# A change to a kernel

A Trainium2 kernel in Tile. Each change is traced through the code before it is run; then its result is given, and at the end why.

## The inputs

From the reference program:

~~~python
D_MODEL = 1024
BATCH = 1
SEQ = 512
DEPTH = 1
GRID_W = 64
HEAD_DIM_A = 128
N_Q_HEADS_A = 8
N_KV_HEADS_A = 2
ROPE_THETA = 10000.0
Q_BLOCK = 128
HEAD_DIM_B = 64
N_HEADS_PER_DIL = 4
DIL_PAIRS = ((128, 1), (512, 4), (2048, 16))
N_HEADS_B = N_HEADS_PER_DIL * len(DIL_PAIRS)
BAND_BLOCK = 64
N_REL_BUCKETS = 32
REL_MAX_DIST = 1024
D_FF = 4 * D_MODEL
D_PLE = 256
NORM_EPS = 1e-6
NEG_INF = -1e30
SPLIT_SIZES = (
    N_Q_HEADS_A * HEAD_DIM_A,
    N_KV_HEADS_A * HEAD_DIM_A,
    N_KV_HEADS_A * HEAD_DIM_A,
    N_HEADS_B * HEAD_DIM_B,
    N_HEADS_B * HEAD_DIM_B,
    N_HEADS_B * HEAD_DIM_B,
    D_MODEL,
    D_MODEL,
)
D_IN_PROJ = sum(SPLIT_SIZES)
MEM_LEN = 256
RET_HEADS = 4
RET_HEAD_DIM = 128
RET_WIDTH = RET_HEADS * RET_HEAD_DIM
DIFF_HEADS = 4
DIFF_HALF_DIM = 64
DIFF_V_DIM = 2 * DIFF_HALF_DIM
DIFF_WIDTH = DIFF_HEADS * DIFF_V_DIM
MIX_WIDTH = RET_WIDTH + DIFF_WIDTH
IN_COLS = 4 * RET_WIDTH + 3 * DIFF_WIDTH
MEM_HEADS = 4
D_FF_2 = 2816
EPS = 1e-6
def setup_inputs(seed=0):
    out = dict(first_inputs(seed))
    for name, value in second_inputs(seed + 1).items():
        if name != "x":
            out[name + "_2"] = value
    return out
def setup_inputs(seed=0):
    import zlib
    import numpy as np
    out = dict(_drawn_inputs(seed))
    spreads = {}
    factors = {'norm_mix_g': 6.079,
     'b_gate': 8.0,
     'q_norm_g': 8.0,
     'k_norm_g': 8.0,
     'norm_ple_g': 7.14,
     'norm_ffn1_2': 5.686,
     'ret_norm_2': 8.0,
     'diff_q_norm_2': 8.0,
     'diff_k_norm_2': 8.0,
     'diff_norm_2': 8.0,
     'norm_mem_q_2': 8.0,
     'norm_mem_kv_2': 8.0,
     'mem_q_norm_2': 8.0,
     'mem_k_norm_2': 8.0,
     'norm_ffn2_2': 8.0,
     'norm_out_2': 2.88}
    for name, (base, spread) in spreads.items():
        noise = np.random.default_rng([zlib.crc32(name.encode()), seed]).standard_normal(out[name].shape)
        drawn = base * np.exp(spread * noise) if base else spread * noise
        out[name] = __import__('jax').numpy.asarray(drawn.astype(out[name].dtype))
    for name, factor in factors.items():
        out[name] = (out[name] * factor).astype(out[name].dtype)
    return out
~~~

## The kernel

This version passes the check below. Parts that the changes do not touch are left out, as marked.

~~~python
import math
from contextlib import ExitStack
import numpy as np
import concourse.bass as bass
import concourse.tile as tile
from concourse import mybir
F32 = mybir.dt.float32
F32R = mybir.dt.float32r
I32 = mybir.dt.int32
AF = mybir.ActivationFunctionType
ALU = mybir.AluOpType
AX = mybir.AxisListType
PSUM = bass.MemoryType.PSUM
DRAM = bass.MemoryType.DRAM
S = 512
D = 1024
P = 128
ML = 256
EPS = 1e-6
NEG = -1e30
MAGIC = float(0x5F3759DF)
LAM_INIT = 0.8 - 0.6 * math.exp(-0.3 * 0)
# ... lines 23 to 30 left out
def t5_bucket(rel):
    nb = 16
    ret = (rel > 0).astype(np.int32) * nb
# ... lines 34 to 40 left out
def constants():
# ... lines 42 to 60 left out
    on = off % 4 == 0
# ... lines 62 to 72 left out
    c["alibi"] = np.ascontiguousarray(al.transpose(1, 0, 2))
# ... lines 74 to 77 left out
    c["decay"] = np.ascontiguousarray(dec.transpose(1, 0, 2).astype(f))
    return c
class Build:
    def __init__(self, tc, ins, out, dbg=None):
        self.tc, self.nc, self.ins, self.out = tc, tc.nc, ins, out
# ... lines 83 to 86 left out
    def pool(self, name, bufs=1, space=None, side=None):
# ... lines 88 to 92 left out
        return self.tc.tile_pool(name=name, bufs=bufs, **kw)
    def chunk(self, name, c0, nc_, k0, nk):
        nc = self.nc
        n = nc_ * nk
        src = self.ins["wts"][self.off:self.off + P * n].rearrange("(p n) -> p n", p=P)
        self.off += P * n
        self.specs.append((name, c0, nc_, k0, nk))
        r = self.wr.tile([P, 1024], F32, tag="wraw", name="wraw")
        nc.sync.dma_start(r[:, :n], src)
        h = self.wh.tile([P, 1024], F32R, tag="whi", name="whi")
        l = self.wh.tile([P, 1024], F32R, tag="wlo", name="wlo")
        nc.scalar.activation(h[:, :n], r[:, :n], AF.Copy)
        nc.vector.tensor_tensor(l[:, :n], r[:, :n], h[:, :n].bitcast(F32), ALU.subtract)
        return (h[:, :n].rearrange("p (k c) -> p k c", k=nk),
                l[:, :n].rearrange("p (k c) -> p k c", k=nk))
    def mm3(self, ps, lh, ll, rh, rl, first, last):
        m = self.nc.tensor.matmul
        m(ps, lh, rh, start=first, stop=False)
        m(ps, lh, rl, start=False, stop=False)
        m(ps, ll, rh, start=False, stop=last)
    def gps(self, n=512):
        t = self.pg.tile([P, 512], F32, tag="g", name="g")
        return t[:, :n] if n != 512 else t
    def sps(self):
        return self.ps.tile([P, 512], F32, tag="s", name="s")
    def aps(self):
        return self.pt.tile([P, 512], F32, tag="a", name="a")
    def weave(self, main, fill, ratio, lead=0.0):
        debt = lead
        with self.tc.manual_schedule(engines={mybir.EngineType.PE}):
            for c in main:
                debt += c * ratio
                while debt > 0:
                    d = next(fill, None)
                    if d is None:
                        break
                    debt -= d
            for _ in fill:
                pass
    def gemmT(self, w, u, ps, k0=0, first=True, last=True, cs=slice(0, 128)):
        h, l = w
        nk = h.shape[1]
        for k in range(nk):
            uh, ul = u[k0 + k]
            self.mm3(ps, h[:, k, cs], l[:, k, cs], uh, ul, first and k == 0, last and k == nk - 1)
    def gemmN(self, w, u, tok, ps, k0, first, last):
        h, l = w
        nk = h.shape[1]
        for k in range(nk):
            uh, ul = u[k0 + k]
            self.mm3(ps, uh[:, tok], ul[:, tok], h[:, k, :], l[:, k, :], first and k == 0, last and k == nk - 1)
    def split(self, src, hi, lo, scale=None):
        nc = self.nc
        if scale is None:
            nc.scalar.activation(hi, src, AF.Copy)
            nc.vector.tensor_tensor(lo, src, hi.bitcast(F32), ALU.subtract)
        else:
            nc.scalar.activation(hi, src, AF.Copy, scale=scale)
            nc.vector.scalar_tensor_tensor(lo, src, scale, hi.bitcast(F32), ALU.mult, ALU.subtract)
    def rsqrt(self, v, n, tag="rs"):
        nc = self.nc
        y = self.sm.tile([P, n], F32, tag=f"{tag}y{n}", name="rsy")
        w = self.sm.tile([P, n], F32, tag=f"{tag}w{n}", name="rsw")
        nc.vector.tensor_scalar(y.bitcast(I32), v.bitcast(I32), -0.5, MAGIC, ALU.mult, ALU.add)
        for _ in range(3):
            nc.vector.scalar_tensor_tensor(w, y, -0.5, y, ALU.mult, ALU.mult)
            nc.vector.tensor_tensor(w, w, v, ALU.mult)
            nc.vector.scalar_tensor_tensor(y, w, 1.5, y, ALU.add, ALU.mult)
        return y
    def small(self, n, tag):
        return self.sm.tile([P, n], F32, tag=f"{tag}{n}", name=tag)
    def transpose(self, out, in_):
        k = in_.shape[0]
        self.nc.tensor.transpose(out, in_, self.ident[:k, :k])
    def squares(self, x, k, acc, scale=None, n=512):
        nc = self.nc
        sq = self.sc.tile([P, 512], F32, tag="sq", name="sq")
        kw = {} if scale is None else {"scale": scale}
        if k == 0:
            nc.scalar.activation(acc[:, :n], x, AF.Square, **kw)
        else:
            nc.scalar.activation(sq[:, :n], x, AF.Square, **kw)
            nc.vector.tensor_tensor(acc[:, :n], acc[:, :n], sq[:, :n], ALU.add)
    def acc_tile(self):
        return self.sc.tile([P, 512], F32, tag="acc", name="acc", bufs=1)
    def stats(self, acc, nb=4):
        nc = self.nc
        ps = self.aps()
        for b in range(nb):
            nc.tensor.matmul(ps[:, b:b + 1], acc[:, b * P:(b + 1) * P], self.ones[:, 0:1], start=True, stop=True)
        v = self.small(nb, "stv")
        nc.vector.tensor_scalar(v, ps[:, :nb], 1.0 / D, EPS, ALU.mult, ALU.add)
        return v
    def bcast(self, col, pool=None, tag="rb"):
        nc = self.nc
        dg = self.sc.tile([P, 4, P], F32, tag="sq", name="dg")
        nc.vector.tensor_tensor(dg, self.ident.unsqueeze(1).to_broadcast([P, 4, P]),
                                col.unsqueeze(2).to_broadcast([P, 4, P]), ALU.mult)
        ps = self.aps()
        nc.tensor.matmul(ps, self.ones, dg.rearrange("p a b -> p (a b)"), start=True, stop=True)
        rb = (pool or self.rbp).tile([P, 512], F32, tag=tag, name=tag)
        nc.scalar.activation(rb, ps, AF.Copy)
        return rb
    def new_u(self, n=512):
        h = self.up.tile([P, 512], F32R, tag="uh", name="uh")
        l = self.up.tile([P, 512], F32R, tag="ul", name="ul")
        return h[:, :n], l[:, :n]
    def norm(self, x, gname, want_b=True, n=512):
        g = self.vec[gname]
        acc = self.acc_tile()
        u = []
        for k in range(8):
            h, l = self.new_u(n)
            self.split(x[k], h, l, scale=g[:, k:k + 1])
            u.append((h, l))
        for k in range(8):
            self.squares(x[k], k, acc, n=n)
        col = self.rsqrt(self.stats(acc, n // P), n // P, "n")
        rb = self.bcast(col) if want_b else None
        return u, col, rb
    def tmp(self, n=512):
        t = self.tp.tile([P, 512], F32, tag="t", name="t")
        return t[:, :n] if n != 512 else t
    def mark(self, name):
        pass
# ... lines 218 to 220 left out
    def run(self):
        tc, nc, es, ins = self.tc, self.nc, self.es, self.ins
# ... lines 223 to 227 left out
        self.sc = es.enter_context(self.pool("sc", bufs=2))
        self.rbp = es.enter_context(self.pool("rb", bufs=1))
        self.tp = es.enter_context(self.pool("tp", bufs=4))
        self.dp = es.enter_context(tc.tile_pool(name="dp", bufs=1, space=DRAM))
        self.pg = es.enter_context(self.pool("pg", bufs=3, space=PSUM))
        self.ps = es.enter_context(self.pool("ps", bufs=3, space=PSUM))
# ... lines 234 to 237 left out
        self.vec = {n: vecs[:, i * 8:(i + 1) * 8] for i, n in enumerate(VEC)}
# ... lines 239 to 251 left out
    def block1(self):
        tc, nc, ins = self.tc, self.nc, self.ins
        L = ExitStack()
        R = ExitStack()
        qk = L.enter_context(self.pool("qk", bufs=12))
        with ExitStack() as X:
            xp = X.enter_context(self.pool("x0", bufs=8, side="right"))
            xs = []
# ... lines 260 to 265 left out
            u, rcol, rb = self.norm(xs, "norm_mix_g")
# ... lines 267 to 293 left out
        qT, kT = [], []
        for part, lst in ((0, qT), (1, kT)):
# ... lines 296 to 309 left out
        for g in range(3):
            ws = [self.chunk("w_in", 1536 + 1536 + g * 256, 256, 4 * j, 4) for j in range(2)]
# ... lines 312 to 330 left out
        def att_b():
            units = [(h, a) for h in range(4) for a in range(4)]
            st = {}
            b12 = {}
            for n in range(len(units) + 2):
                if n < len(units):
# ... lines 337 to 347 left out
                    qs = slice(a * P, (a + 1) * P)
# ... lines 349 to 353 left out
                    sc = bp.tile([P, 768], F32, tag="scb", name="scb")
# ... lines 355 to 359 left out
                if 0 <= n - 2 < len(units):
# ... lines 361 to 364 left out
                    qs = slice(a * P, (a + 1) * P)
                    po = self.aps()
                    hc = slice(h * 64, (h + 1) * 64)
# ... lines 368 to 396 left out
            junk = self.sc.tile([P, 512], F32, tag="sq", name="junk")
# ... lines 398 to 471 left out
        self.weave(att_b(), gemm_a(), 1.25, lead=0.0)
        R.close()
        R = ExitStack()
# ... lines 475 to 496 left out
                    pr = pp.tile([P, S], F32, tag="pr", name="pr", bufs=4)
# ... lines 498 to 513 left out
                        pts[m // 2] = (pp.tile([P, 4, 256], F32R, tag="pth", name="pth"),
                                       pp.tile([P, 4, 256], F32R, tag="ptl", name="ptl"))
# ... lines 516 to 534 left out
        self.weave(att_a(), gemm_gb(), 0.72, lead=1.0)
# ... lines 536 to 538 left out
        M = ExitStack()
        mp = M.enter_context(self.pool("mp", bufs=8, side="right"))
# ... lines 541 to 579 left out
        xs = []
# ... lines 581 to 593 left out
        u, rcol, rb = self.norm(xs, "norm_mlp_g")
# ... lines 595 to 615 left out
        u, rcol, rb = self.norm(xs, "norm_ple_g")
# ... lines 617 to 640 left out
    def open_x(self, side=None, bufs=9):
        self.xes = ExitStack()
        self.xp = self.xes.enter_context(self.pool("x", bufs=bufs, side=side))
    def softmax(self, src, dst, scale=None):
        nc = self.nc
        mx, l = self.small(1, "mx"), self.small(1, "l")
        nc.vector.tensor_reduce(mx, src, AX.X, ALU.max)
        if scale is None:
            nc.vector.tensor_scalar(mx, mx, -1.0, None, ALU.mult)
            nc.scalar.activation(dst, src, AF.Exp, bias=mx, accum_out=l)
        else:
            nc.vector.tensor_scalar(mx, mx, scale, -1.0, ALU.mult, ALU.mult)
            nc.scalar.activation(dst, src, AF.Exp, bias=mx, scale=scale, accum_out=l)
        nc.vector.reciprocal(l, l)
        nc.vector.tensor_scalar(dst, dst, l, None, ALU.mult)
# ... lines 656 to 686 left out
    def block2(self, xs):
        tc, nc, ins = self.tc, self.nc, self.ins
# ... lines 689 to 715 left out
        for k in range(8):
            nc.vector.scalar_tensor_tensor(xs[k], xs[k], gf[:, k:k + 1], rb1, ALU.mult, ALU.mult)
        self.dump("x_b1", xs[0])
        xn = []
        def natural(m, ps):
            t = self.xp.tile([P, S], F32, tag="x", name="x")
            nc.vector.scalar_tensor_tensor(t.rearrange("c (p a) -> c a p", a=4), ps.rearrange("c (a p) -> c a p", a=4), 0.5,
                                           xs[m].rearrange("c (a p) -> c a p", a=4), ALU.mult, ALU.add)
            xn.append(t)
        self.swiglu(xs, u, rb2, "ffn1", natural)
        xs = xn
        self.dump("x_ffn1", xs[0])
        xs = self.hybrid(xs)
        self.dump("x_hyb", xs[0])
        self.memory(xs)
        self.dump("x_mem", xs[0])
        u, rcol, rb = self.norm(xs, "norm_ffn2_2")
        self.swiglu(xs, u, rb, "ffn2", None)
        self.mark("last_norm")
        go = self.vec["norm_out_2"]
        acc = self.acc_tile()
        for k in range(8):
            self.squares(xs[k], k, acc)
        rb = self.bcast(self.rsqrt(self.stats(acc), 4, "n"))
        for k in range(8):
            t = self.tmp()
            nc.vector.scalar_tensor_tensor(t, xs[k], go[:, k:k + 1], rb, ALU.mult, ALU.mult)
            nc.sync.dma_start(self.out[k * P:(k + 1) * P, :], t)
    def hybrid(self, xs):
        tc, nc, ins = self.tc, self.nc, self.ins
        u, rcol, rb = self.norm(xs, "norm_mix_2")
        xscr = self.dp.tile([D, S], F32, name="xscr")
        for k in range(8):
            nc.sync.dma_start(xscr[k * P:(k + 1) * P, :], xs[k])
        self.xes.close()
        L = ExitStack()
        do_p = L.enter_context(self.pool("do"))
        doT = [(do_p.tile([P, S], F32R, name=f"doh{i}"), do_p.tile([P, S], F32R, name=f"dol{i}")) for i in range(4)]
        rv_p = L.enter_context(self.pool("rv"))
        R = ExitStack()
        dp = R.enter_context(self.pool("dp", bufs=2, side="right"))
        lamv = dp.tile([P, 4, 64], F32, tag="lamv", name="lamv", bufs=1)
        nc.scalar.dma_start(lamv, ins["rows"][0:1, 384:640].rearrange("o (a b) -> o a b", a=4).partition_broadcast(P))
        lp = self.small(2, "lp")
        for n in range(2):
            j = self.small(64, "lj")
            nc.vector.tensor_tensor(j, lamv[:, 2 * n, :], lamv[:, 2 * n + 1, :], ALU.mult)
            nc.vector.tensor_reduce(lp[:, n:n + 1], j, AX.X, ALU.add)
        nc.scalar.activation(lp, lp, AF.Exp)
        nlam = do_p.tile([P, 1], F32, name="nlam")
        nc.vector.tensor_tensor(nlam, lp[:, 1:2], lp[:, 0:1], ALU.subtract)
        nc.vector.tensor_scalar(nlam, nlam, -LAM_INIT, None, ALU.add)
        gq = dp.tile([P, 2, 64], F32, tag="dgq", name="dgq", bufs=1)
        nc.scalar.dma_start(gq, ins["rows"][0:1, 256:384].rearrange("o (a b) -> o a b", a=2).partition_broadcast(P))
        gqk = dp.tile([P, 64], F32, tag="gqk", name="gqk", bufs=1)
# ... lines 771 to 776 stand in the diff
        for part, lst in ((0, dqT), (1, dkT)):
            ws = [self.chunk("w_in_2", 2048 + part * 512, 512, 2 * j, 2) for j in range(4)]
            ms = dp.tile([P, 4, 8], F32, tag=f"dms{part}", name=f"dms{part}", bufs=1)
            nat = []
            for a in range(4):
                ps = self.gps()
                for j in range(4):
                    self.gemmN(ws[j], u, slice(a * P, (a + 1) * P), ps, 2 * j, j == 0, j == 3)
# ... lines 785 to 791 stand in the diff
                else:
                    nc.scalar.activation(t, ps, AF.Copy)
                nat.append(t)
# ... lines 795 to 801 stand in the diff
                for a in range(4):
                    n3 = nat[a].rearrange("p (h d) -> p h d", d=64)
                    nc.vector.tensor_tensor(n3, n3, s[:, a].unsqueeze(2).to_broadcast([P, 8, 64]), ALU.mult)
            for i in range(4):
                ps = self.aps()
                for a in range(4):
                    self.transpose(ps[:, a * P:(a + 1) * P], nat[a][:, i * P:(i + 1) * P])
                t = dp.tile([P, S], F32, tag=f"dT{part}", name=f"dT{part}", bufs=4)
                nc.scalar.activation(t, ps, AF.Copy)
                lst.append(t)
        ws = [self.chunk("w_in_2", 3072, 512, 2 * j, 2) for j in range(4)]
        for a in range(4):
            ps = self.gps()
# ... lines 815 to 935 stand in the diff
            ps = self.gps()
            h, l = w
            order = [4, 5, 6, 7, 0, 1, 2, 3]
            for n, k in enumerate(order):
                self.mm3(ps, h[:, k, :], l[:, k, :], allo[k][0], allo[k][1], n == 0, n == 7)
            x0 = self.tmp()
# ... lines 942 to 974 stand in the diff
            nc.vector.tensor_scalar(v, ms.rearrange("p a h -> p (a h)"), 1.0 / 256, EPS, ALU.mult, ALU.add)
            y = self.rsqrt(v, 4, "mk")
            nc.vector.tensor_tensor(y.rearrange("p (a h) -> p a h", a=2), y.rearrange("p (a h) -> p a h", a=2),
                                    mcol.unsqueeze(2).to_broadcast([P, 2, 2]), ALU.mult)
            for a in range(2):
                for h in range(2):
                    tt = nat[a][:, h * 256:(h + 1) * 256]
                    nc.vector.tensor_scalar(tt, tt, y[:, a * 2 + h:a * 2 + h + 1], None, ALU.mult)
            for i in range(4):
                ps = self.aps()
# ... lines 985 to 1064 stand in the diff
    pm = perm()
    a["xT"] = np.ascontiguousarray(np.asarray(inputs["x"])[0][pm].T)
    a["pT"] = np.ascontiguousarray(np.asarray(inputs["p"])[0, 0][pm].T)
    a["memT"] = np.ascontiguousarray(np.asarray(inputs["mem_2"])[0].T)
    cols = [np.asarray(inputs[n]).reshape(-1, P).T for n in VEC + SMALL]
    a["vecs"] = np.ascontiguousarray(np.concatenate(cols, 1))
    a["rows"] = np.ascontiguousarray(np.concatenate([np.asarray(inputs[n]).reshape(1, -1) for n in ROWS], 1))
    a["rel_bias"] = np.ascontiguousarray(np.asarray(inputs["rel_bias"]))
    a.update(constants())
    return a
def pack(inputs, specs):
    w = {}
    out = []
    for name, c0, n, k0, nk in specs:
        if name not in w:
            t = np.asarray(inputs[name])
            w[name] = t[0] if t.ndim == 3 else t
        out.append(w[name][k0 * P:(k0 + nk) * P, c0:c0 + n].reshape(nk, P, n).transpose(1, 0, 2).reshape(-1))
    return np.concatenate(out)
def kernel(**inputs):
    import concourse.bacc as bacc
    from concourse.bass_utils import run_bass_kernel_spmd
    nc = bacc.Bacc("TRN2", target_bir_lowering=False, num_devices=1)
    arrays = host_arrays(inputs)
    ins = {n: nc.dram_tensor(f"in_{n}", v.shape, F32, kind="ExternalInput").ap() for n, v in arrays.items()}
    ins["wts"] = nc.dram_tensor("in_wts", (NW,), F32, kind="ExternalInput").ap()
    out = nc.dram_tensor("out_0_dram", (D, S), F32, kind="ExternalOutput").ap()
    with tile.TileContext(nc) as tc:
        b = Build(tc, ins, out)
# ... lines 1094 to 1098 left out
~~~

## The check

Each version is built for the chip and then run in the instruction-level simulator with its race detector on. The run must end, and the outputs must be finite and agree with the reference within bounds. A version can fail by a data race, a semaphore race, a deadlock, NaN or inf, wrong values, a read of memory that it has not written, or a refusal by the build. The simulator fills memory that was never written with NaN and refuses most reads of bytes that still belong to an earlier tile. Tile gives a tile its slot at its first write; tiles of one tag take their slots in the order in which the code first writes them, while other ready work may be reordered; a deadlock over slots is found when the kernel is built.

## Change 1, to the kernel above

~~~diff
--- before.py
+++ after.py
@@ -771,6 +771,7 @@
         nc.vector.scalar_tensor_tensor(gqk, gq[:, 0], 0.125, gq[:, 1], ALU.mult, ALU.mult)
         alibi = dp.tile([P, 4, 512], F32, tag="alibi", name="alibi", bufs=1)
         nc.scalar.dma_start(alibi, ins["alibi"])
+        self.mark("dqkv")
         dqT, dkT = [], []
         dv = dp.tile([P, 4, 512], F32, tag="dv", name="dv", bufs=1)
         scales = []
@@ -785,7 +786,7 @@
                 sq = self.sc.tile([P, 512], F32, tag="sq", name="sq")
                 nc.scalar.activation(sq, ps, AF.Square, scale=rcol[:, a:a + 1])
                 nc.vector.tensor_reduce(ms[:, a, :], sq.rearrange("p (h d) -> p h d", d=64), AX.X, ALU.add)
-                t = dp.tile([P, 512], F32, tag="dnat", name="dnat", bufs=4)
+                t = self.tmp()
                 if part == 1:
                     nc.vector.tensor_tensor(t.rearrange("p (h d) -> p h d", d=64), ps.rearrange("p (h d) -> p h d", d=64),
                                             gqk.unsqueeze(1).to_broadcast([P, 8, 64]), ALU.mult)
@@ -795,7 +796,7 @@
             v = self.small(32, "dv")
             nc.vector.tensor_scalar(v, ms.rearrange("p a h -> p (a h)"), 1.0 / 64, EPS, ALU.mult, ALU.add)
             y = self.rsqrt(v, 32, "d")
-            s = dp.tile([P, 4, 8], F32, tag=f"dsc{part}", name=f"dsc{part}", bufs=1)
+            s = dp.tile([P, 4, 8], F32, tag=f"dscl{part}", name=f"dscl{part}", bufs=1)
             nc.vector.tensor_tensor(s, y.rearrange("p (a h) -> p a h", a=4), rcol.unsqueeze(2).to_broadcast([P, 4, 8]), ALU.mult)
             scales.append(s)
             if part == 1:
@@ -815,121 +816,169 @@
             for j in range(4):
                 self.gemmN(ws[j], u, slice(a * P, (a + 1) * P), ps, 2 * j, j == 0, j == 3)
             nc.scalar.activation(dv[:, a, :], ps, AF.Copy, scale=rcol[:, a:a + 1])
-        self.mark("differential_attention")
-        for b in range(4):
-            nk = (b + 1) * P
-            qs = slice(b * P, (b + 1) * P)
-            on = dp.tile([P, 512], F32, tag="don", name="don", bufs=1)
-            om = self.small(4, "dom")
-            for h in range(4):
-                pr = []
-                rl = []
-                for m in range(2):
+        def att_d():
+            units = [(b, h) for b in range(4) for h in range(4)]
+            st, ons, oms, late = {}, {}, {}, {}
+            for n in range(len(units) + 6):
+                if n < len(units):
+                    b, h = units[n]
+                    nk = (b + 1) * P
+                    qs = slice(b * P, nk)
+                    pr, rl = [], []
+                    for m in range(2):
+                        ps = self.sps()
+                        r = slice(64 * m, 64 * m + 64)
+                        nc.tensor.matmul(ps[:, :nk], dqT[h][r, qs], dkT[h][r, :nk], start=True, stop=True)
+                        sc = dp.tile([P, 512], F32, tag="dsc", name="dsc", bufs=5)
+                        nc.vector.scalar_tensor_tensor(sc[:, :nk], ps[:, :nk], scales[0][:, b, 2 * h + m:2 * h + m + 1],
+                                                       alibi[:, h, 512 - nk:], ALU.mult, ALU.add)
+                        mx, l = self.small(1, "mx"), self.small(1, "l")
+                        nc.vector.tensor_reduce(mx, sc[:, :nk], AX.X, ALU.max)
+                        nc.vector.tensor_scalar(mx, mx, -1.0, None, ALU.mult)
+                        nc.scalar.activation(sc[:, :nk], sc[:, :nk], AF.Exp, bias=mx, accum_out=l)
+                        rr = self.small(1, f"rl{m}")
+                        nc.vector.reciprocal(rr, l)
+                        pr.append(sc)
+                        rl.append(rr)
+                    nc.vector.tensor_tensor(rl[1], rl[1], nlam, ALU.mult)
+                    nc.vector.tensor_scalar(pr[0][:, :nk], pr[0][:, :nk], rl[0], None, ALU.mult)
+                    nc.vector.scalar_tensor_tensor(pr[0][:, :nk], pr[1][:, :nk], rl[1], pr[0][:, :nk], ALU.mult, ALU.add)
+                    st[n] = pr[0]
+                    yield 0.43 * (b + 1)
+                if n in late:
+                    b, on = late.pop(n)
                     ps = self.aps()
-                    r = slice(64 * m, 64 * m + 64)
-                    nc.tensor.matmul(ps[:, :nk], dqT[h][r, qs], dkT[h][r, :nk], start=True, stop=True)
-                    sc = dp.tile([P, 512], F32, tag="dsc", name="dsc", bufs=3)
-                    nc.vector.scalar_tensor_tensor(sc[:, :nk], ps[:, :nk], scales[0][:, b, 2 * h + m:2 * h + m + 1],
-                                                   alibi[:, h, 512 - nk:], ALU.mult, ALU.add)
-                    mx, l = self.small(1, "mx"), self.small(1, "l")
-                    nc.vector.tensor_reduce(mx, sc[:, :nk], AX.X, ALU.max)
-                    nc.vector.tensor_scalar(mx, mx, -1.0, None, ALU.mult)
-                    nc.scalar.activation(sc[:, :nk], sc[:, :nk], AF.Exp, bias=mx, accum_out=l)
-                    rr = self.small(1, f"rl{m}")
-                    nc.vector.reciprocal(rr, l)
-                    pr.append(sc)
-                    rl.append(rr)
-                nc.vector.tensor_tensor(rl[1], rl[1], nlam, ALU.mult)
-                nc.vector.tensor_scalar(pr[0][:, :nk], pr[0][:, :nk], rl[0], None, ALU.mult)
-                nc.vector.scalar_tensor_tensor(pr[0][:, :nk], pr[1][:, :nk], rl[1], pr[0][:, :nk], ALU.mult, ALU.add)
-                psT = self.aps()
-                for j in range(b + 1):
-                    self.transpose(psT[:, j * P:(j + 1) * P], pr[0][:, j * P:(j + 1) * P])
-                at = dp.tile([P, 512], F32, tag="dat", name="dat")
-                nc.scalar.activation(at[:, :nk], psT[:, :nk], AF.Copy)
-                po = self.aps()
-                for j in range(b + 1):
-                    nc.tensor.matmul(po[:, :P], at[:, j * P:(j + 1) * P], dv[:, j, h * P:(h + 1) * P],
-                                     start=(j == 0), stop=(j == b))
-                sq = self.sc.tile([P, 512], F32, tag="sq", name="sq")
-                nc.scalar.activation(sq[:, :P], po[:, :P], AF.Square, accum_out=om[:, h:h + 1])
-                nc.vector.tensor_copy(on[:, h * P:(h + 1) * P], po[:, :P])
-            v = self.small(4, "dov")
-            nc.vector.tensor_scalar(v, om, 1.0 / P, EPS, ALU.mult, ALU.add)
-            y = self.rsqrt(v, 4, "do")
-            nc.vector.tensor_scalar(y, y, 1.0 - LAM_INIT, None, ALU.mult)
-            o3 = on.rearrange("p (h d) -> p h d", d=P)
-            nc.vector.tensor_tensor(o3, o3, y.unsqueeze(2).to_broadcast([P, 4, P]), ALU.mult)
-            ps = self.aps()
-            for h in range(4):
-                self.transpose(ps[:, h * P:(h + 1) * P], on[:, h * P:(h + 1) * P])
-            for h in range(4):
-                self.split(ps[:, h * P:(h + 1) * P], doT[h][0][:, qs], doT[h][1][:, qs], scale=self.vec["diff_norm_2"])
-        self.mark("retention_q_k_v")
+                    for h in range(4):
+                        self.transpose(ps[:, h * P:(h + 1) * P], on[:, h * P:(h + 1) * P])
+                    for h in range(4):
+                        qs = slice(b * P, (b + 1) * P)
+                        self.split(ps[:, h * P:(h + 1) * P], doT[h][0][:, qs], doT[h][1][:, qs],
+                                   scale=self.vec["diff_norm_2"])
+                    yield 0.43
+                if 0 <= n - 3 < len(units):
+                    b, h = units[n - 3]
+                    at = st.pop(n - 3)
+                    if h == 0:
+                        ons[b] = dp.tile([P, 512], F32, tag="don", name="don")
+                        oms[b] = self.small(4, "dom")
+                    on, om = ons[b], oms[b]
+                    po = self.aps()
+                    for j in range(b + 1):
+                        nc.tensor.matmul(po[:, :P], at[:, j * P:(j + 1) * P], dv[:, j, h * P:(h + 1) * P],
+                                         start=(j == 0), stop=(j == b))
+                    sq = self.sc.tile([P, 512], F32, tag="sq", name="sq")
+                    nc.scalar.activation(sq[:, :P], po[:, :P], AF.Square, accum_out=om[:, h:h + 1])
+                    nc.vector.tensor_copy(on[:, h * P:(h + 1) * P], po[:, :P])
+                    if h == 3:
+                        v = self.small(4, "dov")
+                        nc.vector.tensor_scalar(v, om, 1.0 / P, EPS, ALU.mult, ALU.add)
+                        y = self.rsqrt(v, 4, "do")
+                        nc.vector.tensor_scalar(y, y, 1.0 - LAM_INIT, None, ALU.mult)
+                        o3 = on.rearrange("p (h d) -> p h d", d=P)
+                        nc.vector.tensor_tensor(o3, o3, y.unsqueeze(2).to_broadcast([P, 4, P]), ALU.mult)
+                        late[n + 2] = (b, on)
+                    yield 0.214 * (b + 1)
+                if 0 <= n - 2 < len(units):
+                    b, h = units[n - 2]
+                    nk = (b + 1) * P
+                    psT = self.aps()
+                    for j in range(b + 1):
+                        self.transpose(psT[:, j * P:(j + 1) * P], st[n - 2][:, j * P:(j + 1) * P])
+                    at = dp.tile([P, 512], F32, tag="dat", name="dat")
+                    nc.scalar.activation(at[:, :nk], psT[:, :nk], AF.Copy)
+                    st[n - 2] = at
+                    yield 0.107 * (b + 1)
         rT = []
-        for i in range(8):
-            w = self.chunk("w_in_2", i * P, P, 0, 8)
-            ps = self.gps()
-            self.gemmT(w, u, ps)
-            t = rv_p.tile([P, S], F32, tag="rT", name="rT", bufs=8)
-            nc.vector.tensor_tensor(t, ps, rb, ALU.mult)
-            rT.append(t)
+        rv = rv_p.tile([P, 4, 512], F32, tag="rv", name="rv", bufs=1)
+        def gemm_r():
+            for i in range(8):
+                w = self.chunk("w_in_2", i * P, P, 0, 8)
+                ps = self.gps()
+                for k in range(8):
+                    self.mm3(ps, w[0][:, k, :], w[1][:, k, :], *u[k], k == 0, k == 7)
+                    yield 0.65
+                t = rv_p.tile([P, S], F32, tag="rT", name="rT", bufs=8)
+                nc.vector.tensor_tensor(t, ps, rb, ALU.mult)
+                rT.append(t)
+            ws = [self.chunk("w_in_2", 1024, 512, 2 * j, 2) for j in range(4)]
+            for a in range(4):
+                ps = self.gps()
+                for j in range(4):
+                    self.gemmN(ws[j], u, slice(a * P, (a + 1) * P), ps, 2 * j, j == 0, j == 3)
+                    yield 1.3
+                nc.scalar.activation(rv[:, a, :], ps, AF.Copy, scale=rcol[:, a:a + 1])
+        self.mark("diff")
+        self.weave(att_d(), gemm_r(), 1.6, lead=0.0)
         R.close()
         R = ExitStack()
-        self.open_x("right", 8)
         rp = R.enter_context(self.pool("rp", bufs=2, side="right"))
-        rv = rp.tile([P, 4, 512], F32, tag="rv", name="rv", bufs=1)
-        ws = [self.chunk("w_in_2", 1024, 512, 2 * j, 2) for j in range(4)]
-        for a in range(4):
-            ps = self.gps()
-            for j in range(4):
-                self.gemmN(ws[j], u, slice(a * P, (a + 1) * P), ps, 2 * j, j == 0, j == 3)
-            nc.scalar.activation(rv[:, a, :], ps, AF.Copy, scale=rcol[:, a:a + 1])
         decay = rp.tile([P, 4, 512], F32, tag="decay", name="decay", bufs=1)
         nc.scalar.dma_start(decay, ins["decay"])
-        nat = [rp.tile([P, 512], F32, tag="rnat", name="rnat", bufs=4) for _ in range(4)]
-        for h in range(4):
-            st = []
-            for m in range(4):
-                ps = self.aps()
-                nq = S - m * P
-                nc.tensor.matmul(ps[:, :nq], rT[4 + h][:, m * P:(m + 1) * P], rT[h][:, m * P:], start=True, stop=True)
-                t = rp.tile([P, 512], F32, tag="st", name="st", bufs=6)
-                nc.vector.tensor_tensor(t[:, m * P:], ps[:, :nq], decay[:, h, :nq], ALU.mult)
-                st.append(t)
-            for n in range(4):
-                po = self.aps()
-                for m in range(n + 1):
-                    nc.tensor.matmul(po[:, :P], st[m][:, n * P:(n + 1) * P], rv[:, m, h * P:(h + 1) * P],
-                                     start=(m == 0), stop=(m == n))
-                bs = self.small(6, "bs")
-                mv = self.small(2, "mv")
-                nc.vector.bn_stats(bs, po[:, :P])
-                nc.vector.bn_aggr(mv, bs)
-                v = self.small(1, "gv")
-                nc.vector.tensor_scalar(v, mv[:, 1:2], EPS, None, ALU.add)
-                y = self.rsqrt(v, 1, "g")
-                nc.vector.tensor_scalar(nat[n][:, h * P:(h + 1) * P], po[:, :P], mv[:, 0:1], y, ALU.subtract, ALU.mult)
+        nat = []
+        def ret():
+            sts = {}
+            for h in range(5):
+                if h < 4:
+                    st = sts[h] = []
+                    for m in range(4):
+                        ps = self.sps()
+                        nq = S - m * P
+                        nc.tensor.matmul(ps[:, :nq], rT[4 + h][:, m * P:(m + 1) * P], rT[h][:, m * P:], start=True, stop=True)
+                        t = rp.tile([P, 512], F32, tag="st", name="st", bufs=8)
+                        nc.vector.tensor_tensor(t[:, m * P:], ps[:, :nq], decay[:, h, :nq], ALU.mult)
+                        st.append(t)
+                        yield 0.214 * (4 - m)
+                if h > 0:
+                    st = sts.pop(h - 1)
+                    hc = slice((h - 1) * P, h * P)
+                    po = self.aps()
+                    for n in range(4):
+                        for m in range(n + 1):
+                            nc.tensor.matmul(po[:, n * P:(n + 1) * P], st[m][:, n * P:(n + 1) * P], rv[:, m, hc],
+                                             start=(m == 0), stop=(m == n))
+                        yield 0.214 * (n + 1)
+                    t = rp.tile([P, 512], F32, tag="rnat", name="rnat", bufs=4)
+                    nc.scalar.activation(t, po, AF.Copy)
+                    mv = self.small(8, "mv")
+                    for n in range(4):
+                        bs = self.small(6, "bs")
+                        nc.vector.bn_stats(bs, t[:, n * P:(n + 1) * P])
+                        nc.vector.bn_aggr(mv[:, 2 * n:2 * n + 2], bs)
+                    v = self.small(4, "gv")
+                    nc.vector.tensor_scalar(v, mv.rearrange("p (n s) -> p n s", s=2)[:, :, 1], EPS, None, ALU.add)
+                    y = self.rsqrt(v, 4, "g")
+                    for n in range(4):
+                        tn = t[:, n * P:(n + 1) * P]
+                        nc.vector.tensor_scalar(tn, tn, mv[:, 2 * n:2 * n + 1], y[:, n:n + 1], ALU.subtract, ALU.mult)
+                    nat.append(t)
         rg = []
-        for i in range(4):
-            w = self.chunk("w_in_2", 1536 + i * P, P, 0, 8)
-            ps = self.gps()
-            self.gemmT(w, u, ps)
-            t = rp.tile([P, S], F32, tag="rg", name="rg", bufs=4)
-            nc.vector.tensor_tensor(t, ps, rb, ALU.mult)
-            nc.scalar.activation(t, t, AF.Silu)
-            rg.append(t)
+        def gemm_rg():
+            for i in range(4):
+                w = self.chunk("w_in_2", 1536 + i * P, P, 0, 8)
+                ps = self.gps()
+                for k in range(8):
+                    self.mm3(ps, w[0][:, k, :], w[1][:, k, :], *u[k], k == 0, k == 7)
+                    yield 0.65
+                t = rp.tile([P, S], F32, tag="rg", name="rg", bufs=4)
+                nc.vector.tensor_tensor(t, ps, rb, ALU.mult)
+                nc.scalar.activation(t, t, AF.Silu)
+                rg.append(t)
+        self.mark("ret")
+        self.weave(ret(), gemm_rg(), 0.9)
         roT = []
         for h in range(4):
             ps = self.aps()
             for n in range(4):
-                self.transpose(ps[:, n * P:(n + 1) * P], nat[n][:, h * P:(h + 1) * P])
+                self.transpose(ps[:, n * P:(n + 1) * P], nat[h][:, n * P:(n + 1) * P])
             t = self.tmp()
             nc.vector.scalar_tensor_tensor(t, ps, self.vec["ret_norm_2"], rg[h], ALU.mult, ALU.mult)
             o = self.new_u()
             self.split(t, *o)
             roT.append(o)
+        R.close()
+        self.open_x("right", 8)
         allo = roT + doT
+        self.mark("wout2")
         xo = []
         for m in range(8):
             w = self.chunk("w_out_2", m * P, P, 0, 8)
@@ -942,33 +991,50 @@
             nc.sync.dma_start(x0, xscr[m * P:(m + 1) * P, :])
             xo.append(self.xp.tile([P, S], F32, tag="x", name="x"))
             nc.vector.tensor_tensor(xo[m], ps, x0, ALU.add)
-        R.close()
         L.close()
         return xo
     def memory(self, xs):
         tc, nc, ins = self.tc, self.nc, self.ins
         L = ExitStack()
         mp = L.enter_context(self.pool("mp2", bufs=1))
-        self.mark("keys_and_values_of_the")
-        um, mcol, _ = self.norm(self.load_mem(mp), "norm_mem_kv_2", want_b=False, n=ML)
+        self.mark("memk")
+        g = self.vec["norm_mem_kv_2"]
+        acc = self.acc_tile()
+        um = []
+        for k in range(8):
+            t = self.tmp(ML)
+            nc.scalar.dma_start(t, ins["memT"][k * P:(k + 1) * P, :])
+            h = mp.tile([P, ML], F32R, name=f"umh{k}")
+            l = mp.tile([P, ML], F32R, name=f"uml{k}")
+            self.split(t, h, l, scale=g[:, k:k + 1])
+            self.squares(t, k, acc, n=ML)
+            um.append((h, l))
+        mcol = mp.tile([P, 2], F32, name="mcol")
+        nc.vector.tensor_copy(mcol, self.rsqrt(self.stats(acc, 2), 2, "n"))
         gk = self.cp.tile([P, 2], F32, name="gqk2")
         nc.vector.scalar_tensor_tensor(gk, self.vec["mem_q_norm_2"], 1.0 / 16, self.vec["mem_k_norm_2"], ALU.mult, ALU.mult)
         kT = [mp.tile([P, ML], F32, name=f"mk{i}") for i in range(8)]
         vh = mp.tile([P, 2, D], F32R, name="mvh")
         vl = mp.tile([P, 2, D], F32R, name="mvl")
+        def natural(w, src, tok, ps, fine):
+            for j in range(4):
+                self.gemmN(w[j], src, tok, ps, 2 * j, j == 0, j == 3)
+                if fine:
+                    yield 1.3
+        def head_sums(ps, col, ms):
+            for h in range(2):
+                sq = self.sc.tile([P, 512], F32, tag="sq", name="sq")
+                nc.scalar.activation(sq[:, :256], ps[:, h * 256:(h + 1) * 256], AF.Square, scale=col, accum_out=ms[:, h:h + 1])
         for c in range(2):
             ws = [self.chunk("mem_w_kv_2", c * 512, 512, 2 * j, 2) for j in range(4)]
             ms = mp.tile([P, 2, 2], F32, name=f"mms{c}")
             nat = []
             for a in range(2):
                 ps = self.gps()
-                for j in range(4):
-                    self.gemmN(ws[j], um, slice(a * P, (a + 1) * P), ps, 2 * j, j == 0, j == 3)
-                for h in range(2):
-                    sq = self.sc.tile([P, 512], F32, tag="sq", name="sq")
-                    nc.scalar.activation(sq[:, :256], ps[:, h * 256:(h + 1) * 256], AF.Square,
-                                         scale=mcol[:, a:a + 1], accum_out=ms[:, a, h:h + 1])
-                t = mp.tile([P, 512], F32, tag="mnat", name="mnat", bufs=4)
+                for _ in natural(ws, um, slice(a * P, (a + 1) * P), ps, False):
+                    pass
+                head_sums(ps, mcol[:, a:a + 1], ms[:, a])
+                t = self.tmp()
                 nc.scalar.activation(t, ps, AF.Copy)
                 nat.append(t)
             v = self.small(4, "mkv")
@@ -985,80 +1051,113 @@
                 for a in range(2):
                     self.transpose(ps[:, a * P:(a + 1) * P], nat[a][:, i * P:(i + 1) * P])
                 nc.scalar.activation(kT[c * 4 + i], ps[:, :ML], AF.Copy, scale=gk[:, i % 2:i % 2 + 1])
-        for c in range(2):
+        self.mark("memq")
+        u, rcol, rb = self.norm(xs, "norm_mem_q_2", want_b=False)
+        oT = [(mp.tile([P, S], F32R, name=f"moh{i}"), mp.tile([P, S], F32R, name=f"mol{i}")) for i in range(4)]
+        scl = {}
+        qTs = {}
+        def gemm_v(c):
             ws = [self.chunk("mem_w_kv_2", D + c * 512, 512, 2 * j, 2) for j in range(4)]
             for a in range(2):
                 ps = self.gps()
-                for j in range(4):
-                    self.gemmN(ws[j], um, slice(a * P, (a + 1) * P), ps, 2 * j, j == 0, j == 3)
+                yield from natural(ws, um, slice(a * P, (a + 1) * P), ps, True)
                 self.split(ps, vh[:, a, c * 512:(c + 1) * 512], vl[:, a, c * 512:(c + 1) * 512], scale=mcol[:, a:a + 1])
-        self.mark("queries")
-        u, rcol, rb = self.norm(xs, "norm_mem_q_2", want_b=False)
-        oT = [(mp.tile([P, S], F32R, name=f"moh{i}"), mp.tile([P, S], F32R, name=f"mol{i}")) for i in range(4)]
-        for c in range(2):
+        def gemm_q(c):
             ws = [self.chunk("mem_w_q_2", c * 512, 512, 2 * j, 2) for j in range(4)]
             ms = mp.tile([P, 4, 2], F32, name=f"mqs{c}")
             nat = []
             for a in range(4):
                 ps = self.gps()
-                for j in range(4):
-                    self.gemmN(ws[j], u, slice(a * P, (a + 1) * P), ps, 2 * j, j == 0, j == 3)
-                for h in range(2):
-                    sq = self.sc.tile([P, 512], F32, tag="sq", name="sq")
-                    nc.scalar.activation(sq[:, :256], ps[:, h * 256:(h + 1) * 256], AF.Square,
-                                         scale=rcol[:, a:a + 1], accum_out=ms[:, a, h:h + 1])
-                t = mp.tile([P, 512], F32, tag="mnat", name="mnat", bufs=4)
+                yield from natural(ws, u, slice(a * P, (a + 1) * P), ps, True)
+                head_sums(ps, rcol[:, a:a + 1], ms[:, a])
+                t = self.tmp()
                 nc.scalar.activation(t, ps, AF.Copy)
                 nat.append(t)
             v = self.small(8, "mqv")
             nc.vector.tensor_scalar(v, ms.rearrange("p a h -> p (a h)"), 1.0 / 256, EPS, ALU.mult, ALU.add)
             y = self.rsqrt(v, 8, "mq")
-            s = mp.tile([P, 4, 2], F32, name=f"mqsc{c}")
+            s = scl[c] = mp.tile([P, 4, 2], F32, name=f"mqsc{c}")
             nc.vector.tensor_tensor(s, y.rearrange("p (a h) -> p a h", a=4), rcol.unsqueeze(2).to_broadcast([P, 4, 2]), ALU.mult)
-            qT = []
+            qTs[c] = []
             for i in range(4):
                 ps = self.aps()
                 for a in range(4):
                     self.transpose(ps[:, a * P:(a + 1) * P], nat[a][:, i * P:(i + 1) * P])
                 t = mp.tile([P, S], F32, tag="mqT", name="mqT", bufs=4)
                 nc.scalar.activation(t, ps, AF.Copy)
-                qT.append(t)
-            if c == 1:
-                oT += [self.new_u() for _ in range(4)]
-            for hh in range(2):
-                h = c * 2 + hh
-                pth = mp.tile([P, 2, S], F32R, tag="mpth", name="mpth", bufs=1)
-                ptl = mp.tile([P, 2, S], F32R, tag="mptl", name="mptl", bufs=1)
-                for b in range(4):
+                qTs[c].append(t)
+                yield 0.43
+        def att_m(c):
+            units = [(hh, b) for hh in range(2) for b in range(4)]
+            st, pts, due = {}, {}, {}
+            for n in range(len(units) + 4):
+                if n < len(units):
+                    hh, b = units[n]
+                    h = c * 2 + hh
                     qs = slice(b * P, (b + 1) * P)
-                    ps = self.aps()
+                    ps = self.sps()
                     for i in range(2):
-                        nc.tensor.matmul(ps[:, :ML], qT[hh * 2 + i][:, qs], kT[h * 2 + i], start=(i == 0), stop=(i == 1))
+                        nc.tensor.matmul(ps[:, :ML], qTs[c][hh * 2 + i][:, qs], kT[h * 2 + i], start=(i == 0), stop=(i == 1))
                     pr = mp.tile([P, ML], F32, tag="mpr", name="mpr", bufs=3)
-                    self.softmax(ps[:, :ML], pr, scale=s[:, b, hh:hh + 1])
+                    self.softmax(ps[:, :ML], pr, scale=scl[c][:, b, hh:hh + 1])
+                    st[n] = pr
+                    yield 0.43
+                if n in due:
+                    hh = due.pop(n)
+                    h = c * 2 + hh
+                    pth, ptl = pts.pop(hh)
+                    for i in range(2):
+                        po = self.aps()
+                        vc = slice(h * 256 + i * P, h * 256 + (i + 1) * P)
+                        for j in range(2):
+                            self.mm3(po, vh[:, j, vc], vl[:, j, vc], pth[:, j, :], ptl[:, j, :], j == 0, j == 1)
+                        self.split(po, *oT[h * 2 + i])
+                        yield 1.3
+                if 0 <= n - 2 < len(units):
+                    hh, b = units[n - 2]
+                    if b == 0:
+                        pts[hh] = (mp.tile([P, 2, S], F32R, tag="mpth", name="mpth", bufs=1),
+                                   mp.tile([P, 2, S], F32R, tag="mptl", name="mptl", bufs=1))
+                    pth, ptl = pts[hh]
+                    pr = st.pop(n - 2)
                     psT = self.aps()
                     for j in range(2):
                         self.transpose(psT[:, j * P:(j + 1) * P], pr[:, j * P:(j + 1) * P])
+                    qs = slice(b * P, (b + 1) * P)
                     self.split(psT[:, :ML].rearrange("k (j q) -> k j q", j=2), pth[:, :, qs], ptl[:, :, qs])
-                for i in range(2):
-                    po = self.aps()
-                    vc = slice(h * 256 + i * P, h * 256 + (i + 1) * P)
-                    for j in range(2):
-                        self.mm3(po, vh[:, j, vc], vl[:, j, vc], pth[:, j, :], ptl[:, j, :], j == 0, j == 1)
-                    self.split(po, *oT[h * 2 + i])
+                    if b == 3:
+                        due[n + 1] = hh
+                    yield 0.21
+        def chain(*gs):
+            for g_ in gs:
+                yield from g_
+        pend = []
+        def gemm_o():
+            for m in range(3):
+                w = self.chunk("mem_w_o_2", m * P, P, 0, 8)
+                ps = self.gps()
+                for k in range(4):
+                    self.mm3(ps, w[0][:, k, :], w[1][:, k, :], *oT[k], k == 0, False)
+                    yield 0.65
+                pend.append((w, ps))
+        for _ in gemm_q(0):
+            pass
+        self.mark("matt0")
+        self.weave(att_m(0), chain(gemm_v(0), gemm_q(1)), 1.6, lead=7.0)
+        self.mark("matt1")
+        oT += [self.new_u() for _ in range(4)]
+        self.weave(att_m(1), chain(gemm_v(1), gemm_o()), 0.8, lead=5.0)
+        self.mark("memo")
         for m in range(8):
-            w = self.chunk("mem_w_o_2", m * P, P, 0, 8)
-            ps = self.gps()
-            self.gemmT(w, oT, ps)
+            if m < 3:
+                w, ps = pend[m]
+            else:
+                w = self.chunk("mem_w_o_2", m * P, P, 0, 8)
+                ps = self.gps()
+            for k in range(4 if m < 3 else 0, 8):
+                self.mm3(ps, w[0][:, k, :], w[1][:, k, :], *oT[k], k == 0, k == 7)
             nc.vector.tensor_tensor(xs[m], xs[m], ps, ALU.add)
         L.close()
-    def load_mem(self, pool):
-        ts = []
-        for k in range(8):
-            t = pool.tile([P, ML], F32, tag="memx", name="memx", bufs=2)
-            self.nc.scalar.dma_start(t, self.ins["memT"][k * P:(k + 1) * P, :])
-            ts.append(t)
-        return ts
 NW = 44302336
 def host_arrays(inputs):
     a = {}
~~~

### Trace

1. The hunks in order:
 - `dnat` tiles become `self.tmp()` (tag `t`, 4 slots), and `dsc{part}` is renamed `dscl{part}`.
 - Differential attention becomes the generator `att_d`. Scores use `sps`, `dsc` has 5 slots, `don` takes the pool's 2, and `late` delays the output transposes. It is woven with `gemm_r`, which fills `rT` and `rv`.
 - Retention becomes `ret`: `st` has 8 slots and one `po` bank holds four column blocks. It is woven with `gemm_rg`. `open_x` moves after `R.close()`.
 - `memory`: `um` moves into `mp`, and `mnat` becomes `self.tmp()`. `gemm_v`, `gemm_q`, `att_m` and `gemm_o` are woven twice. `vh`/`vl` are now filled inside the weaves, and `pend` holds three banks.

2. Does `self.tmp()` hold too many tiles in the q/k loop? Each part holds four `nat` tiles, read by the transposes before the next part writes. Four slots serve four tiles, and nothing else takes tag `t` there. Closed.

3. `att_d` indices. At n=0, `st[0]=pr[0]`. At n=2 the transposes read `st[0]` and store `at`. At n=3 `st.pop(0)` gives that `at`. A middle trip: unit 3 (b=0, h=3) reaches the `po` part at n=6 and sets `late[8]`. The last: unit 15 at n=18 sets `late[20]`, inside `range(22)`. `on` for b=1 is first written at n=7 while b=0's is still live, so two slots serve. `dsc` at unit n has live `pr[0]` of n-2, n-1 and n, plus `pr[1]` of n and perhaps n-1, which makes five. `dat`: `at(n-3)` is read before `at(n-2)` is made, so two slots serve. No cycle appears.

4. The PE order is fixed by `manual_schedule`. Is there a wait backwards in `att_d`? `po(n-3)` needs the `at` copied one step earlier. The score matmuls need only `sps` slots, which the vector engine's score operation frees. `gemm_r` uses `pg` banks and touches neither. Closed on the printed lines; the `pt` pool's size is on a left-out line.

5. `ret`: four groups share one bank through `start=(m == 0)`. The Trainium skill's PSUM page says a first matmul clears the written bits of the whole 2 KiB bank on the quadrants it writes but not the data, and that two groups open at once in the same bank and quadrant cannot both begin with such a clear. Group n ends with `stop=(m == n)` before group n+1 starts, so the finished columns keep their sums. `st` tiles: h=1 adds four to h=0's four, and h=0's are read before h=2 writes, so eight slots suffice. `st[m]` is written from column m·128 and read at n≥m. `nat` now holds one head per tile, and the transposes read `nat[h][:, n*P:...]`, which matches. `mv[..., 1]` picks the four variances, all written by `bn_aggr`. The layout is right.

6. `memory`, first weave: who writes `vh`/`vl` before `att_m(0)` reads them? The read is in `if n in due`. Unit 3 is handled at n=5 and sets `due[6]`. Main costs issued before that body: n=0 and 1 give 0.43 each, n=2 to 5 give 0.64 each, and n=6's scores give 0.43, in all 3.85. Debt is 7.0 + 1.6·3.85 = 13.16. `gemm_v(0)` has 2·4 yields of 1.3, or 10.4, and the split for a=1 runs on the ninth `next`. Since 10.4 < 13.16, the ninth call is made. Both rows of columns 0:512 are written. This closes with 2.76 to spare.

7. `mqT` has 4 slots, and `qTs[0]` is read in `att_m(0)` while `gemm_q(1)` makes four more. Its first transposes come after 10.4 + 16·1.3 = 31.2 of fill. The main total is 8·0.43 + 8·0.21 + 4·1.3 = 10.32, so debt reaches only 7 + 16.5 = 23.5. They fall in the tail `for _ in fill`, after the last score. No cycle.

8. Second weave: `self.weave(att_m(1), chain(gemm_v(1), gemm_o()), 0.8, lead=5.0)`. The same question gets new numbers. The main costs before the `due` body at n=6 are again 3.85, so debt is 5.0 + 0.8·3.85 = 8.08. `next(fill)` is called while debt remains: six calls pay 7.8 and leave 0.28, and the seventh pays 9.1 and leaves −1.02. The loop stops at seven calls.
 - Calls 1 to 4 are a=0, j=0 to 3.
 - Call 5 issues the split of row 0 into columns 512:1024, then a=1, j=0.
 - Calls 6 and 7 are a=1, j=1 and 2.
 - j=3 of a=1 and `self.split(ps, vh[:, 1, 512:1024], vl[:, 1, 512:1024], ...)` are still unissued, since they need calls 8 and 9.

9. What does the body at n=6 read? hh=0 and c=1 give h=2. For i=0, `vc = slice(512, 640)`, and j runs over 0 and 1 in `self.mm3(po, vh[:, j, vc], vl[:, j, vc], ...)`. The j=1 operands are `vh[:, 1, 512:640]` and `vl[:, 1, 512:640]`. Does anything else write them? `gemm_v(0)` covers columns 0:512 only, and the only other mention of the tiles is their allocation. Could Tile order the later split before this read? The reader is issued first, so the dependency recorded is write after read, and the fixed PE order keeps the matmul ahead even of a=1's j=3. Nothing closes this one.

10. Is i=1 covered? After i=0, `yield 1.3` adds 1.04 to −1.02, leaving 0.02, so one call runs (j=3) and the split is still not issued. Thus `vh[:, 1, 640:768]` is unwritten too. The error does not depend on timing, because the generators are counted when the kernel is traced.

11. Remaining places. `gemm_o` reads only `oT[0..3]`, complete after the first weave. `pend` holds three `pg` banks and later adds k=4 to 7 with no new start. The second four `oT` tiles come from `new_u` after `u`'s last reader. Pool sizes on left-out lines are not judged.

12. Weighing: a stationary operand is read in bytes that this tile has never received, on every schedule. They hold NaN fill or an earlier pool's data, so the refused read precedes any output check. The forecast is a read of unwritten memory in `att_m(1)`. NaN reaching the output is the lesser alternative.

Verdict before the run: it reads memory that it has not written, or goes out of bounds (chance of passing: 4 in 100).

### Result

The version read memory that it had not written, or went out of bounds.

~~~text
RuntimeError: Attempt to read data for sbuf tensor mvh_12309 (id: 1891) accessed memory that's potentially conflicting with
  - rT_11103 (line 900, 
~~~

## Trying a fix

Steps 8 to 10 found it: `mvh_12309` is `vh`, read at row 1, columns 512:768, before its split. The bytes still belong to the earlier tile `rT_11103`, to which line 900 belongs; the message is cut there. The ninth fill call needs a debt above 10.4.

~~~diff
--- before.py
+++ after.py
@@ -1147,5 +1147,5 @@
         self.mark("matt1")
         oT += [self.new_u() for _ in range(4)]
-        self.weave(att_m(1), chain(gemm_v(1), gemm_o()), 0.8, lead=5.0)
+        self.weave(att_m(1), chain(gemm_v(1), gemm_o()), 0.8, lead=8.0)
         self.mark("memo")
         for m in range(8):
~~~

The debt before the first `due` body becomes 8.0 + 0.8·3.85 = 11.08. Eight calls pay 10.4, so the ninth issues the row 1 split first, with 0.68 to spare. The first weave already has 2.76. No tile is added, and `gemm_o` still reads only finished `oT[0..3]` and holds three `pg` banks. A second fault behind the refused read, in values or slot order, remains the main risk. Chance of passing: 86 in 100.

The patched version passed the check.

The run confirms the count: with `lead=8.0`, 11.08 exceeds 10.4, so the row 1 split is issued before its first reader, and the check passes; the patched version was not run on a chip. The patch cures the fault by that order and keeps both weaves. It gives up the change's lead of 5.0. The order still rests on costs, with 0.68 spare here and 2.76 in the first weave.

## Why change 1 failed

Tile takes its dependencies from the order in which the code issues instructions, so a reader issued first cannot wait for the write it needs. The check itself refuses most reads of an earlier tile's bytes, this matmul's among them. In the earlier kernel both `mem_w_kv_2` value passes were issued before the queries.

By the code, a chip would be harmed: the matmul is issued ahead of its weights' write and would multiply bytes left by an earlier tile, for `vh` the tile `rT` that the message names (not run).

The trace in hindsight. The forecast was right. Steps 8 and 9 decided it and hold, as do the first weave's count in step 6 and the one extra call in step 10. The message settles the doubt in step 12 between NaN fill and an earlier pool's data: the bytes were `rT`'s. Step 4 left the size of the `pt` pool open, and step 11 left pool sizes unjudged, both on left-out lines. The patched version keeps the rest of the change as it is.

To carry over. When a producer loop is turned into a fill generator paced by cost, count the `next` calls made before each consumer body, for every weave with its own ratio and lead. The write after a generator's last yield needs one call more than its yields.
